# A change to a kernel

A Trainium2 kernel in Tile for eight cores. Each change is traced through the code before it is run; then its result is given, and at the end why.

## The inputs

From the reference program:

~~~python
D_MODEL = 1024
BATCH = 1
SEQ = 256
DEPTH = 2
HEAD_DIM = 64
D_MIX = D_MODEL
DN_HEADS = 6
DN_WIDTH = DN_HEADS * HEAD_DIM
FX_HEADS = 6
FX_WIDTH = FX_HEADS * HEAD_DIM
POOL_GROUPS = 4
POOL_WIDTH = D_MIX - DN_WIDTH - FX_WIDTH
POOL_GROUP_DIM = POOL_WIDTH // POOL_GROUPS
POOL_WINDOWS = (2, 4, 8, 16)
CONV_WIDTH = 4
DN_CHUNK = 64
FX_BLOCK = 128
D_FF = 2816
N_EXPERTS = 8
TOP_K = 2
D_FF_EXPERT = 1536
N_DENSE = (DEPTH + 1) // 2
N_MOE = DEPTH // 2
EPS = 1e-6
N_IN = 4 * DN_WIDTH + 2 * DN_HEADS + 3 * FX_WIDTH + FX_HEADS + POOL_WIDTH
kernel_name = 'hybrid_deltanet_fox_pool_moe'
F32 = jnp.float32
_drawn_inputs = setup_float32
def setup_float32(seed: int = 0) -> dict:
    key = jax.random.key(0)
    ks = list(jax.random.split(key, 32))
    counter = [0]
    def nk():
        counter[0] += 1
        return ks[counter[0] - 1]
    def nrm(shape, scale):
        return scale * jax.random.normal(nk(), shape, F32)
    def gain(shape):
        return 1.0 + nrm(shape, 0.05)
    L = DEPTH
    x = nrm((BATCH, SEQ, D_MODEL), 1.0)
    norm1 = gain((L, D_MODEL))
    w_in = nrm((L, D_MODEL, N_IN), D_MODEL ** -0.5)
    dn_conv = nrm((L, CONV_WIDTH, 3 * DN_WIDTH), CONV_WIDTH ** -0.5)
    dn_a_log = jnp.log(jax.random.uniform(nk(), (L, DN_HEADS), F32, 1.0, 16.0))
    dt0 = jnp.exp(jax.random.uniform(nk(), (L, DN_HEADS), F32, math.log(1e-3), math.log(1e-1)))
    dn_dt_bias = dt0 + jnp.log(-jnp.expm1(-dt0))
    dn_onorm = gain((L, HEAD_DIM))
    fx_qnorm = gain((L, HEAD_DIM))
    fx_knorm = gain((L, HEAD_DIM))
    fx_f_bias = 2.0 + nrm((L, FX_HEADS), 0.5)
    pool_w = nrm((L, POOL_GROUPS, POOL_GROUP_DIM, POOL_GROUP_DIM), POOL_GROUP_DIM ** -0.5)
    pool_scale = 1.0 + nrm((L, POOL_WIDTH), 0.1)
    w_out = nrm((L, D_MIX, D_MODEL), 0.5 * D_MIX ** -0.5)
    norm2 = gain((L, D_MODEL))
    ffn_gate = nrm((N_DENSE, D_MODEL, D_FF), D_MODEL ** -0.5)
    ffn_up = nrm((N_DENSE, D_MODEL, D_FF), D_MODEL ** -0.5)
    ffn_down = nrm((N_DENSE, D_FF, D_MODEL), 0.5 * D_FF ** -0.5)
    router = nrm((N_MOE, D_MODEL, N_EXPERTS), D_MODEL ** -0.5)
    moe_gate = nrm((N_MOE, N_EXPERTS, D_MODEL, D_FF_EXPERT), D_MODEL ** -0.5)
    moe_up = nrm((N_MOE, N_EXPERTS, D_MODEL, D_FF_EXPERT), D_MODEL ** -0.5)
    moe_down = nrm((N_MOE, N_EXPERTS, D_FF_EXPERT, D_MODEL), 0.5 * D_FF_EXPERT ** -0.5)
    return {'x': x, 'norm1': norm1, 'w_in': w_in, 'dn_conv': dn_conv, 'dn_a_log': dn_a_log,
            'dn_dt_bias': dn_dt_bias, 'dn_onorm': dn_onorm, 'fx_qnorm': fx_qnorm, 'fx_knorm': fx_knorm,
            'fx_f_bias': fx_f_bias, 'pool_w': pool_w, 'pool_scale': pool_scale, 'w_out': w_out,
            'norm2': norm2, 'ffn_gate': ffn_gate, 'ffn_up': ffn_up, 'ffn_down': ffn_down,
            'router': router, 'moe_gate': moe_gate, 'moe_up': moe_up, 'moe_down': moe_down}
def setup_float32(seed=0):
    import zlib
    import numpy as np
    out = dict(_drawn_inputs(seed))
    spreads = {}
    factors = {'fx_qnorm': 3.781, 'fx_knorm': 3.669}
    for name, (base, spread) in spreads.items():
        noise = np.random.default_rng([zlib.crc32(name.encode()), seed]).standard_normal(out[name].shape)
        drawn = base * np.exp(spread * noise) if base else spread * noise
        out[name] = __import__('jax').numpy.asarray(drawn.astype(out[name].dtype))
    for name, factor in factors.items():
        out[name] = (out[name] * factor).astype(out[name].dtype)
    return out
def setup_inputs():
    return {k: jnp.asarray(v).astype(jnp.bfloat16) for k, v in setup_float32(0).items()}
~~~

## The kernel

This version passes the check below. Parts that the changes do not touch are left out, as marked.

~~~python
import contextlib
import concourse.bass as bass
from concourse import mybir
F32 = mybir.dt.float32
BF = mybir.dt.bfloat16
I32 = mybir.dt.int32
AF = mybir.ActivationFunctionType
OP = mybir.AluOpType
AX = mybir.AxisListType
ET = mybir.EngineType
GROUPS = [list(range(8))]
AX8 = ("core_a", "core_b", "hbm")
EPS = 1e-6
NEG = -1.0e30
CLAMP = 40.0
LNEXP = "natural_log_exp_and_others"
def input_shard_spec():
    return {
        "w_out": (None, None, AX8),
        "ffn_gate": (None, None, AX8),
        "ffn_up": (None, None, AX8),
        "ffn_down": (None, AX8, None),
        "router": (None, AX8, None),
        "moe_gate": (None, AX8, None, None),
        "moe_up": (None, AX8, None, None),
        "moe_down": (None, AX8, None, None),
    }
def kernel(tc, ins, outs):
    nc = tc.nc
    with (
        tc.sbuf_pool(name="const", bufs=1) as cp,
        tc.sbuf_pool(name="work", bufs=1) as wp,
        tc.psum_pool(name="psum", bufs=2) as pp,
        nc.allow_low_precision("bf16 operands with fp32 accumulation"),
    ):
        with tc.manual_schedule(engines={ET.PE, ET.Activation, ET.DVE, ET.Pool}):
            _body(tc, nc, ins, outs[0], cp, wp, pp)
def _body(tc, nc, ins, out, cp, wp, pp):
    V, A, G, PE, SP = nc.vector, nc.scalar, nc.gpsimd, nc.tensor, nc.sync
    mm = PE.matmul
    def ct(shape, dt, name):
        return cp.tile(shape, dt, name=name)
    def wt(shape, dt, name, bufs=1):
        return wp.tile(shape, dt, name=name, tag=name, bufs=bufs)
    def ps(tag, shape, dt=F32):
        return pp.tile(shape, dt, name="ps_" + tag, tag=tag, bufs=1 if tag in ("c0", "c1") else 2)
    def rng(v, lo, hi):
        return nc.s_assert_within(v, lo, hi, skip_runtime_bounds_check_because="function of the core index in range(8)")
    def off(eng):
        pid = eng.partition_id()
        is6 = rng(eng.snap((pid * 43) >> 8), 0, 1)
        is7 = rng(eng.snap((pid + 1) >> 3), 0, 1)
        h = rng(eng.snap(pid - is6 - is7), 0, 5)
        return pid, is6, is7, h
    def spin(n, rhs=None, tag="pj"):
        w = 512 if rhs is None else 256
        p = ps(tag, [128, 512])
        for i in range(n):
            mm(p[:, 0:w], lhsT=warm[:, 0:128], rhs=warm[:] if rhs is None else rhs,
               start=True, stop=True)
# ... lines 61 to 64 left out
    A.dma_start(out=stg0[:], in_=ins["norm1"][0].rearrange("(k p) -> k p", p=128))
    A.preload_act_table_set(LNEXP)
    xtok = cp.tile([128, 2, 1024], BF, name="xtok", tag="ag", bufs=3)
    xsrc = ins["x"][0].rearrange("(b p) f -> p b f", p=128)
    for b in range(2):
        SP.dma_start(out=xtok[:, b, :], in_=xsrc[:, b, :])
    W3, W4 = [], []
    for l in range(2):
        W3.append(cp.tile([128, 8, 3, 128], BF, name=f"W3_{l}", tag=f"W3_{l}"))
# ... lines 74 to 76 left out
    def load_wab(l, e):
        e.dma_start(out=wab[:, l, :, 0:12], in_=wv[l][:, :, 1536:1548])
        e.dma_start(out=wab[:, l, :, 12:18], in_=wv[l][:, :, 2700:2706])
    load_wab(0, A)
    pb3 = ct([70, 3, 12], BF, "pb3")
    def load_pb3():
      for j, nm in enumerate(("dn_dt_bias", "dn_a_log", "fx_f_bias")):
        SP.dma_start(out=pb3[64:70, j, :], in_=ins[nm].rearrange("l h -> (l h)").unsqueeze(0).to_broadcast([6, 12]))
    pid, is6, is7, h = off(SP)
    def load_w3(l, b):
        if b == 0:
            o1 = h * 64 + is6 * (2706 - 320) + is7 * 128
            o2 = h * 64 + 1548 + is6 * (2770 - 1868) + is7 * 128
        else:
            o1 = h * 64 + 384 * b
            o2 = h * 64 + 1548 + 384 * b
        SP.dma_start(out=W3[l][:, :, b, 0:64], in_=wv[l][:, :, bass.ds(rng(SP.snap(o1), 0, 2898), 64)])
        SP.dma_start(out=W3[l][:, :, b, 64:128], in_=wv[l][:, :, bass.ds(rng(SP.snap(o2), 0, 2898), 64)])
    def load_w4(l):
        SP.dma_start(out=W4[l][:, :, 0:64], in_=wv[l][:, :, bass.ds(h * 64 + 1152, 64)])
# ... lines 97 to 101 left out
    SP.dma_start(out=stgA[0:8, :], in_=cv[:, 0, bass.ds(h * 64, 64)])
    SP.dma_start(out=stgA[8:16, :], in_=cv[:, 1, bass.ds(h * 64, 64)])
    SP.dma_start(out=stgA[16:24, :], in_=cv[:, 2, bass.ds(h * 64, 64)])
# ... lines 105 to 109 left out
    SP.dma_start(out=stag[0:2, 64:128], in_=ins["fx_qnorm"][:, :])
    SP.dma_start(out=stag[2:4, 64:128], in_=ins["fx_knorm"][:, :])
    SP.dma_start(out=stag[4:6, 0:64], in_=ins["dn_onorm"][:, :])
    SP.dma_start(out=stag[6:8, :], in_=ins["pool_scale"][:, bass.ds(is7 * 128, 128)])
    SP.dma_start(out=stag[8:10, :], in_=ins["norm1"][:, bass.ds(pid * 128, 128)])
    SP.dma_start(out=stag[10:12, :], in_=ins["norm2"][:, bass.ds(pid * 128, 128)])
    pw0 = ct([128, 2, 64], BF, "pw0")
    SP.dma_start(out=pw0[:], in_=ins["pool_w"][:, bass.ds(is7 * 2, 2)].rearrange("l g c d -> (g c) l d"))
    Wrb = ct([128, 8], BF, "Wrb")
    SP.dma_start(out=Wrb[:], in_=ins["router"][0])
    Wo = ct([128, 2, 8, 128], BF, "Wo")
    def load_wo(l):
        wo = ins["w_out"][l]
        SP.dma_start(out=Wo[0:64, l, 0:6, :], in_=wo[0:384, :].rearrange("(k p) c -> p k c", p=64))
        SP.dma_start(out=Wo[64:128, l, 0:6, :], in_=wo[384:768, :].rearrange("(k p) c -> p k c", p=64))
        SP.dma_start(out=Wo[:, l, 6:8, :], in_=wo[768:1024, :].rearrange("(k p) c -> p k c", p=128))
# ... lines 126 to 129 left out
    SP.dma_start(out=Wg[:], in_=ins["ffn_gate"][0].rearrange("(k p) c -> p k c", p=128))
    SP.dma_start(out=Wu[:], in_=ins["ffn_up"][0].rearrange("(k p) c -> p k c", p=128))
    SP.dma_start(out=Wd[:, 0:2, :], in_=ins["ffn_down"][0, 0:256, :].rearrange("(k p) c -> p k c", p=128))
    SP.dma_start(out=Wd[0:96, 2, :], in_=ins["ffn_down"][0, 256:352, :])
# ... lines 134 to 140 left out
    Md = ct([128, 12, 1024], BF, "Md")
# ... lines 142 to 144 left out
    def load_moe(k):
        SP.dma_start(out=Mg[:, k:k + 2, :], in_=mg[:, k:k + 2, :])
        SP.dma_start(out=Mu[:, k:k + 2, :], in_=mu[:, k:k + 2, :])
    SP.dma_start(out=Mg[:, 0:2, :], in_=mg[:, 0:2, :])
    def load_moe_mid():
        V.memset(Mg[0:1, 2:6:2, 0:1], 0.0)
        V.memset(Mu[0:1, 2:6:2, 0:1], 0.0)
        load_moe(2)
        load_moe(4)
    def load_moe_rest():
        V.memset(Mg[0:1, 6, 0:1], 0.0)
        V.memset(Mu[0:1, 0:8:6, 0:1], 0.0)
        V.memset(Md[0:1, 0:12:4, 0:1], 0.0)
        SP.dma_start(out=Mu[:, 0:2, :], in_=mu[:, 0:2, :])
        load_moe(6)
        for k in range(0, 12, 4):
            SP.dma_start(out=Md[:, k:k + 4, :], in_=md[:, k:k + 4, :])
# ... lines 162 to 168 left out
    R = slice(64, 70)
# ... lines 170 to 177 left out
    TLF = ct([128, 128], F32, "TLF")
# ... lines 179 to 206 left out
    ident = ct([128, 128], BF, "ident")
    V.tensor_scalar(ident[:], io_i[:], io_pf[:], None, OP.is_equal)
    identf = ct([128, 128], F32, "identf")
# ... lines 210 to 219 left out
    def ecol(i):
        return e6[R, i:i + 1]
    rc_ = ct([70, 16], F32, "rc_")
    def rcol(i):
        return rc_[R, i:i + 1]
# ... lines 225 to 244 left out
    def rsqrt(o, i, scale=1.0, post=-0.5):
        A.activation(o, i, AF.Ln, bias=epst[0:o.shape[0], :], scale=scale)
        A.activation(o, o, AF.Exp, scale=post)
    xT0 = cp.tile([128, 8, 256], BF, name="xT0", tag="ag", bufs=3)
    gT = ct([128, 8], F32, "gT")
    pg0 = ps("pj", [128, 8], BF)
    PE.transpose(pg0[:], stg0[:], ident[0:8, 0:8])
    V.tensor_copy(gT[:], pg0[:])
    junk = cp.tile([128, 8, 128], BF, name="junk", tag="agh", bufs=4)
# ... lines 254 to 257 left out
    for q, tag in enumerate(("c0", "c1", "fx", "pj")):
        px = ps(tag, [128, 2, 256], BF)
        for b in range(2):
            for k in range(2):
                PE.transpose(px[:, k, 128 * b:128 * b + 128],
                             xtok[:, b, (2 * q + k) * 128:(2 * q + k + 1) * 128], ident[:])
        for k in range(2):
            kk = 2 * q + k
            if kk not in (3, 5, 7):
                V.tensor_scalar(xT0[:, kk, :], px[:, k, :], gT[:, kk:kk + 1], None, OP.mult)
            else:
                A.activation(xT0[:, kk, :], px[:, k, :], AF.Copy, scale=gT[:, kk:kk + 1])
    def w4_cols(l):
        for j, (c0, s0) in enumerate(((hv, 0), (hv + 6, 1), (hv + 12, 2))):
            V.tensor_copy(W4[l][:, :, 64 + s0:70:3], wab[:, l, :, bass.ds(c0, 1)].to_broadcast([128, 8, 2]))
    spin(2)
    w4_cols(0)
    dg = wt([128, 2, 128], F32, "dg")
    for b in range(2):
        V.tensor_scalar(dg[:, b, :], identf[:], ss0[:, b:b + 1], 16.0 * 1024, OP.mult, OP.mult)
    pr0 = ps("fx", [128, 256])
    for b in range(2):
        mm(pr0[:, 128 * b:128 * b + 128], lhsT=onesr[:], rhs=dg[:, b, :], start=True, stop=True)
    r0 = wt([128, 256], F32, "r")
    A.copy(r0[:], pr0[:])
    def first_r():
        return r0
    win = ct([128, 1], F32, "win")
    ic16 = ct([128, 16], F32, "ic16")
# ... lines 287 to 289 left out
    V.tensor_scalar(rc_[R, 4:6], pt6[R, 0:2], rcol(0), None, OP.mult)
    V.scalar_tensor_tensor(rc_[R, 4:6], pt6[R, 4:6], rcol(10), rc_[R, 4:6], OP.mult, OP.add)
    V.tensor_scalar(win[:], sel[:, 1:2], 2.0, 2.0, OP.mult, OP.add)
    V.scalar_tensor_tensor(win[:], sel[:, 2:3], 4.0, win[:], OP.mult, OP.add)
    V.scalar_tensor_tensor(win[:], sel[:, 3:4], 8.0, win[:], OP.mult, OP.add)
    V.tensor_scalar(ic16[:], io_i[:, 0:16], 1.0, win[:], OP.add, OP.min)
    V.reciprocal(ic16[:], ic16[:])
    ea = ct([70, 2], F32, "ea")
    A.activation(ea[R, :], pt6[R, 2:4], AF.Exp)
    def rscales():
        for l in range(2):
            G.tensor_scalar(rcol(11 + l), ea[R, l:l + 1], ecol(0), -1.0, OP.mult, OP.mult)
            G.tensor_scalar(rcol(6 + l), ea[R, l:l + 1], ecol(3), -1.0, OP.mult, OP.mult)
            G.tensor_tensor(rcol(6 + l), rcol(6 + l), fb[R, :], OP.add)
    lmask = ct([128, 3, 128], BF, "lmask")
    for i, b in enumerate((2, 16)):
        vi = wt([128, 128], F32, "vi", 2)
        G.iota(vi[:], pattern=[[1, 128 // b], [0, b]], base=0, channel_multiplier=0,
               allow_small_or_imprecise_dtypes=True)
        G.tensor_scalar(lmask[:, 2 - 2 * i, :], vi[:], jf[:, i:i + 1], None, OP.is_equal)
    G.tensor_tensor(lmask[:, 1, :], lmask[:, 0, :], lmask[:, 2, :], OP.subtract)
    same16 = wt([128, 128], BF, "same16")
    G.tensor_copy(same16[:], lmask[:, 0, :])
    G.tensor_tensor(lmask[:, 0, :], ident[:], lmask[:, 2, :], OP.subtract)
    G.tensor_scalar(lmask[:, 2, :], same16[:], -1.0, 1.0, OP.mult, OP.add)
    cdiag = ct([64, 24, 64], BF, "cdiag")
    sA_ = ct([64, 24], F32, "sA_")
    def conv_cols():
        p = ps("c1", [64, 24], BF)
        PE.transpose(p[:], stgA[:], ident[0:24, 0:24])
        A.copy(sA_[:], p[:])
    def conv_diags(l):
        for b in (1, 0, 2):
            r = b * 8 + l * 4
            G.tensor_tensor(cdiag[:, r:r + 4, :], ident[0:64, 0:64].unsqueeze(1).to_broadcast([64, 4, 64]),
                            sA_[:, r:r + 4].unsqueeze(2).to_broadcast([64, 4, 64]), OP.mult)
    sT = ct([128, 12], F32, "sT")
    pls_ = ct([128, 2], F32, "pls_")
# ... lines 328 to 331 left out
    def pool_consts():
        G.tensor_copy(icnt[:], ic16[:, 15:16].to_broadcast([128, 256]))
        G.tensor_copy(icnt[:, 0:16], ic16[:])
    def late_params():
        p = ps("pj", [128, 12], BF)
        PE.transpose(p[:], stag[0:12, :], ident[0:12, 0:12])
        A.copy(sT[:], p[:])
        G.tensor_scalar(sT[:, 0:2], sT[:, 0:2], 0.125, None, OP.mult)
        G.tensor_scalar(onq[:], sT[0:64, 4:6], hsel[0:64, :], None, OP.mult)
        G.tensor_scalar(pls_[:], sT[:, 6:8], psel[:], None, OP.mult)
    def residual():
        pr = ps("c0", [128, 256])
        for b in range(2):
            mm(pr[:, b * 128:(b + 1) * 128], lhsT=xtok[:, b, bass.ds(pidp * 128, 128)], rhs=ident[:],
               start=True, stop=True)
        A.copy(res0[:], pr[:])
    io1 = ct([128, 128], F32, "io1")
    tri = ct([128, 128], BF, "tri")
    onesb = ct([128, 128], BF, "onesb")
    Wr = ct([128, 8], F32, "Wr")
    def moe_consts():
        G.tensor_scalar(io1[:], io_i[:], 1.0, None, OP.add)
        G.tensor_scalar(tri[:], io_i[:], io_pf[:], None, OP.is_ge)
        G.memset(onesb[:], 1.0)
        G.tensor_copy(Wr[:], Wrb[:])
    def exchange(sends, name):
        with multi([d for d, *_ in sends]) as send:
            for d, src, kind, pat in sends:
                send(d, src, kind, pat)
    @contextlib.contextmanager
    def multi(dsts):
        with tc.collective(replica_groups=GROUPS, shared_outs=[d[:] for d in dsts], sems=len(dsts)) as cc:
            sems, pend = list(cc.sems), []
            def send(d, src, kind, pat):
                sem = sems.pop(0)
                inc = cc.remote_dma_broadcast_einops(d[:], src, remote_sem=sem, **{kind: pat})
                pend.append((sem, inc, d))
            def wait():
                for sem, inc, d in pend:
                    cc.wait_inc(sem, inc, acquire=[d[:]])
                pend.clear()
            send.wait = wait
            yield send
            wait()
    def agtile(name):
        return cp.tile([128, 8, 256], BF, name=name, tag="ag", bufs=3)
    def allgather(src, name):
        dst = agtile(name)
        exchange([(dst, src, "repeat", "R p f -> S p R f")], name)
        return dst
    def share_x(res, gcol, name):
        xs = wt([128, 256], BF, "xs")
        V.tensor_scalar(xs[:], res[:], gcol, None, OP.mult)
        sq = wt([128, 256], BF, "sqs")
        A.activation(sq[:], res[:], AF.Square)
        p = ps("fx", [16, 256])
        mm(p[:], lhsT=ones16[:], rhs=sq[:], start=True, stop=True)
        ssr = wt([16, 256], BF, "ssr")
        V.tensor_copy(ssr[:], p[:])
        spin(3)
        spin(8, xs[:])
        dst = agtile(name)
        ssa = wt([128, 256], BF, "ssa")
        exchange([(dst, xs[:], "repeat", "R p f -> S p R f"),
                  (ssa, ssr[:], "repeat", "R p f -> S (R p) f")], name)
        return dst, ssa
    def row_rms(ssa):
        p = ps("fx", [128, 256])
        mm(p[:], lhsT=onesh[:], rhs=ssa[:], start=True, stop=True)
        r = wt([128, 256], F32, "r")
        rsqrt(r[:], p[:])
        return r
    D = slice(0, 64)
    H = slice(64, 128)
    JB = ((0, 256, 0), (256, 128, 128))
    def mixer(l, xT, rfun):
        pad = wt([128, 3, 260], BF, "pad")
        G.memset(pad[:, :, 0:4], 0.0)
        p4 = ps("pj", [70, 256])
        for k in range(8):
            if l and k == 4:
                r = rfun()
            mm(p4[:], lhsT=W4[l][:, k, :], rhs=xT[:, k, :], start=(k == 0), stop=(k == 7))
# ... lines 415 to 426 left out
        sz = wt([64, 256], F32, "sz")
        G.tensor_scalar(sz[:], t4[D, :], -CLAMP, None, OP.max)
        gz = wt([64, 256], F32, "gz")
        qk = wt([128, 2, 256], BF, "qk")
        vT = wt([128, 256], BF, "vT")
        val = wt([70, 256], F32, "val")
        XR, XL, XLb = (xrow[:, i, :] for i in range(3))
        pj = {}
        def proj(b, tag):
            pj[b] = ps(tag, [128, 256])
            for k in range(8):
                mm(pj[b][:], lhsT=W3[l][:, k, b, :], rhs=xT[:, k, :], start=(k == 0), stop=(k == 7))
        def scaled(b):
            V.tensor_tensor(pad[:, b, 4:260], pj[b][:], r[:], OP.mult)
        pc = {}
        sk = wt([64, 256], F32, "sk")
        sv = wt([64, 256], F32, "sv")
        sq = wt([64, 256], F32, "sq")
        def conv(b, tag):
            pc[b] = ps(tag, [64, 256])
            for tau in range(4):
                mm(pc[b][:], lhsT=cdiag[:, b * 8 + l * 4 + tau, :], rhs=pad[D, b, 1 + tau:257 + tau],
                   start=(tau == 0), stop=(tau == 3))
        def sig(t, i, src=None):
            A.activation(t, t if src is None else src, AF.Ln if i == 1 else AF.Exp, **(
                dict(bias=1.0) if i == 1 else dict(scale=-1.0)))
        def clamped(t, b):
            V.tensor_scalar(t, pc[b][:], -CLAMP, None, OP.max)
        sig(sz[:], 0)
        proj(1, "pj")
        scaled(1)
        G.tensor_copy(qk[H, 1, :], pad[H, 1, 4:260])
        V.tensor_scalar(rx[R, :], t4[R, :], rcol(2), rcol(4 + l), OP.mult, OP.add)
        proj(0, "c0")
        conv(1, "fx")
        scaled(0)
        G.tensor_copy(qk[H, 0, :], pad[H, 0, 4:260])
# ... lines 464 to 466 left out
        for i in range(3):
            sig(sk[:], i)
        V.scalar_tensor_tensor(rx[R, :], rx[R, :], 0.0, ra[R, :], OP.max, OP.add)
        V.tensor_tensor_scan(val[R, :], keep[R, :], rx[R, :], 0.0, OP.mult, OP.add)
        proj(2, "c1")
        conv(0, "sx")
        A.activation(XR[R, :], val[R, :], AF.Identity, scale=rcol(6 + l), bias=rcol(8))
        sig(sz[:], 1)
        V.tensor_scalar(XLb[R, :], val[R, :], rcol(11 + l), rcol(15), OP.mult, OP.add)
        sqk = wt([128, 2, 256], BF, "sqk")
        V.tensor_tensor(qk[D, 1, :], sk[:], pc[1][:], OP.mult)
        V.tensor_tensor(sqk[:, 1, :], qk[:, 1, :], qk[:, 1, :], OP.mult)
        scaled(2)
        V.tensor_scalar(XL[R, :], val[R, :], rcol(11 + l), rcol(9), OP.mult, OP.add)
        A.activation(sq[:], pc[0][:], AF.Relu, bias=clampt[D, :])
        if l == 0:
            late_params()
            pool_consts()
        Z = 16
# ... lines 486 to 490 left out
        G.memset(sA[:, 0:1], 0.0)
        G.tensor_tensor(sA[:, 1:], xp[:, 1:], xp[:, 0:Z + 255], OP.add)
        for w, c in ((2, 1), (4, 2), (8, 3)):
            G.tensor_tensor(tA[:, w:], sA[:, 0:Z + 256 - w], sel[:, c:c + 1].to_broadcast([128, Z + 256 - w]), OP.mult)
            G.tensor_tensor(sA[:, w:], sA[:, w:], tA[:, w:], OP.add)
            if w == 2:
                G.tensor_copy(vT[H], pad[H, 2, 4:260])
# ... lines 498 to 500 left out
        def expo_mat(x_, lhs, js=(0, 1)):
            for j in js:
                c0, n, i0 = JB[j]
                mm(x_[:, c0:c0 + n], lhsT=lhs[:, 128 * j:128 * j + 128], rhs=XR[:, i0:i0 + n], start=True, stop=False)
                mm(x_[:, c0:c0 + 128], lhsT=ident[:], rhs=mP[:], start=False, stop=True)
        EA = wt([128, 512], BF, "EA")
        EP = wt([128, 384], BF, "EP")
        rn = wt([128, 2, 256], F32, "rn")
        qn = wt([128, 2, 256], BF, "qn")
        spin(2 if l else 4, tag="c0")
        pn1 = ps("pj", [128, 256])
        mm(pn1[:], lhsT=bd[:], rhs=sqk[:, 1, :], start=True, stop=True)
        XA = ps("c0", [128, 512])
        expo_mat(XA, XLb)
        conv(2, "fx")
        rsqrt(rn[:, 1, :], pn1[:])
        A.activation(EA[:, 0:384], XA[:, 0:384], AF.Exp)
        V.scalar_tensor_tensor(qn[:, 1, :], qk[:, 1, :], sT[:, 2 + l:3 + l], rn[:, 1, :], OP.mult, OP.mult)
        XP = ps("fx", [128, 512])
        KK = ps("pj", [128, 512])
        for j, (c0, n, i0) in enumerate(JB):
            mm(KK[:, c0:c0 + n], lhsT=qn[D, 1, 128 * j:128 * j + 128], rhs=qn[D, 1, i0:i0 + n], start=True, stop=True)
        A.activation(sq[:], sq[:], AF.Exp, scale=-1.0, bias=clampt[D, :])
        sig(sq[:], 1)
# ... lines 525 to 527 left out
        def diag(t):
            return t.rearrange("p (a b) -> p a b", a=2)[:, :, 0:128]
        def lm(i):
            return lmask[:, i, :].unsqueeze(1).to_broadcast([128, 2, 128])
        Sl = wt([128, 3, 2, 128], BF, "Sl")
        EA0 = wt([128, 2, 128], BF, "EA0")
        V.tensor_tensor(EA0[:], diag(EA[:]), lm(0), OP.mult)
        V.tensor_tensor(Sl[:, 0], diag(KK[:]), EA0[:], OP.mult)
        S = wt([128, 2, 256], BF, "S")
        Sf = S[:].rearrange("p a b -> p (a b)")
        V.scalar_tensor_tensor(Sf[:, 0:384], KK[:, 0:384], -1.0, EA[:, 0:384], OP.mult, OP.mult)
        def masked(i):
            V.tensor_tensor(Sl[:, i], S[:, :, 0:128], lm(i), OP.mult)
# ... lines 541 to 544 left out
        PT = wt([128, 2, 256], BF, "PT")
# ... lines 546 to 552 left out
        FT = wt([128, 3, 128], BF, "FT")
# ... lines 554 to 558 left out
        def scores(qb, early):
            n = 128 * (qb + 1)
            if early:
                sc[qb] = ps("sx", [128, 256])
                mm(sc[qb][:, 0:n], lhsT=TLF[:], rhs=XR[:, 0:n], start=True, stop=False)
                mm(sc[qb][:, n - 128:n], lhsT=ident[:], rhs=mF[:], start=False, stop=False)
            else:
                mm(sc[qb][:, 0:n], lhsT=qn[H, 0, 128 * qb:128 * qb + 128], rhs=qn[H, 1, 0:n], start=False, stop=True)
        def rowmax(qb):
            n = 128 * (qb + 1)
            V.tensor_reduce(nmx[:, qb:qb + 1], sc[qb][:, 0:n], AX.X, OP.max, negate=True)
        def expo(qb):
            n = 128 * (qb + 1)
            A.activation(pe[:, qb, 0:n], sc[qb][:, 0:n], AF.Exp, bias=nmx[:, qb:qb + 1], accum_out=rs[:, qb:qb + 1])
        def norm(qb):
            V.reciprocal(rs[:, qb:qb + 1], rs[:, qb:qb + 1])
            V.tensor_scalar(rd[:, qb, :], ident[:], rs[:, qb:qb + 1], None, OP.mult)
        def after_0():
            V.tensor_tensor(qk[D, 0, :], sq[:], pc[0][:], OP.mult)
            V.tensor_tensor(sqk[:, 0, :], qk[:, 0, :], qk[:, 0, :], OP.mult)
            sig(sv[:], 1)
            sig(sz[:], 2)
            G.tensor_tensor(gz[:], sz[:], t4[D, :], OP.mult)
            expo_mat(XP, XL, (0,))
            pb = ps("pj", [128, 2])
            for j in range(2):
                mm(pb[:, j:j + 1], lhsT=XR[:, 128 * j:128 * j + 128], rhs=bcol[:], start=True, stop=True)
            st["pb"] = pb
        def after_a1():
            pn0 = ps("pj", [128, 256])
            mm(pn0[:], lhsT=bd[:], rhs=sqk[:, 0, :], start=True, stop=True)
            sig(sv[:], 2)
            A.activation(beta[:], st["pb"][:], AF.Exp)
            A.activation(rn[:, 0, :], pn0[:], AF.Ln, bias=epst[:])
            masked(2)
        def after_b1():
            V.tensor_tensor(vT[D], sv[:], pc[2][:], OP.mult)
            expo_mat(XP, XL, (1,))
            A.activation(rn[:, 0, :], rn[:, 0, :], AF.Exp, scale=-0.5)
            p = ps("pj", [128, 128], BF)
            PE.transpose(p[:], S[:, 0, 128:256], ident[:])
            V.tensor_copy(L10[:], p[:])
        def after_c1():
            V.scalar_tensor_tensor(qn[:, 0, :], qk[:, 0, :], sT[:, l:l + 1], rn[:, 0, :], OP.mult, OP.mult)
            A.activation(EP[:], XP[:, 0:384], AF.Exp)
            ptv = ps("pj", [128, 2, 128], BF)
            for j in range(2):
                PE.transpose(ptv[:, j, :], vT[:, 128 * j:128 * j + 128], ident[:])
            st["ptv"] = ptv
            scores(0, True)
        def after_d1():
            scores(1, False)
            for j in range(2):
                V.tensor_scalar(Rv[:, j, :], st["ptv"][:, j, 0:64], beta[:, j:j + 1], None, OP.mult)
            A.copy(Vf[:], st["ptv"][:, :, 64:128])
        def after_a2():
            scores(0, False)
            QK = ps("pj", [128, 512])
            for j, (c0, n, i0) in enumerate(JB):
                mm(QK[:, c0:c0 + n], lhsT=qn[D, 1, 128 * j:128 * j + 128], rhs=qn[D, 0, i0:i0 + n],
                   start=True, stop=True)
            rowmax(1)
            V.tensor_tensor(PT[:, 1, 0:128], QK[:, 256:384], EP[:, 256:384], OP.mult)
            st["QK"] = QK
        def after_b2():
            expo(1)
            rowmax(0)
            V.tensor_tensor(PT[:, 0, :], st["QK"][:, 0:256], EP[:, 0:256], OP.mult)
            st["py"] = ps("pj", [128, 256])
            mm(st["py"][:], lhsT=pw[:, l, :], rhs=yp[:], start=True, stop=True)
        def after_c2():
            expo(0)
            norm(1)
        def after_d2():
            A.activation(plm[:], st["py"][:], AF.Copy, scale=pls_[:, l:l + 1])
        def stage(n, build, name, bufs=1):
            out_ = []
            for d in range(2):
                p = ps(f"c{d}", [128, n, 128])
                build(p, d)
                t = wt([128, n, 128], BF, f"{name}{d}", bufs)
                (V.tensor_copy if d == 0 else A.copy)(t[:], p[:])
                out_.append(t)
            for _ in range(2):
                mm(XP[:, 384:512], lhsT=warm[:, 0:128], rhs=warm[:, 0:128], start=True, stop=True)
            return out_
        def acc(o, *terms):
            for i, (a_, b_) in enumerate(terms):
                mm(o, lhsT=a_, rhs=b_, start=(i == 0), stop=(i == len(terms) - 1))
        I_ = ident[:]
        masked(1)
        scores(1, True)
        def b0(p, d):
            acc(p[:, 1, :], (I_, I_), (Sl[:, 0, d, :], I_))
            acc(p[:, 0, :], (I_, I_), (I_, Sl[:, 0, d, :]))
        T = stage(2, b0, "xy", 2)
        after_0()
        for g, hooks in ((1, (after_a1, after_b1, after_c1, after_d1)), (2, (after_a2, after_b2, after_c2, after_d2))):
            def ba(p, d):
                acc(p[:, 0, :], (Sl[:, g, d, :], T[d][:, 1, :]))
                acc(p[:, 1, :], (T[d][:, 1, :], Sl[:, g, d, :]))
            E1 = stage(2, ba, "e")
            hooks[0]()
            def bb(p, d):
                e, et = E1[d][:, 0, :], E1[d][:, 1, :]
                acc(p[:, 0, :], (et, e))
                acc(p[:, 1, :], (e, et))
                acc(p[:, 2, :], (I_, T[d][:, 0, :]), (e, T[d][:, 0, :]))
            E2 = stage(3, bb, "f")
            hooks[1]()
            def bc(p, d):
                e, et, ft = (E2[d][:, i, :] for i in range(3))
                acc(p[:, 0, :], (et, e))
                acc(p[:, 1, :], (I_, ft), (e, ft))
            E4 = stage(2, bc, "g")
            hooks[2]()
            def bd_(p, d):
                e, gt = E4[d][:, 0, :], E4[d][:, 1, :]
                acc(p[:, 0, :], (I_, gt), (e, gt))
                if g == 1:
                    acc(p[:, 1, :], (gt, I_), (gt, e))
            T = stage(2 if g == 1 else 1, bd_, "xy" if g == 1 else "xz", 2 if g == 1 else 1)
            hooks[3]()
        def fox0():
            ppt = ps("fx", [128, 3, 128])
            for i, (qb, k0) in enumerate(((0, 0), (1, 0), (1, 128))):
                mm(ppt[:, i, :], lhsT=pe[:, qb, k0:k0 + 128], rhs=rd[:, qb, :], start=True, stop=True)
            V.tensor_copy(FT[:], ppt[:])
        def fox():
            pf = ps("fx", [128, 256])
            mm(pf[H, :], lhsT=Vf[:, 0, :], rhs=FT[:, 0:2, :].rearrange("p a b -> p (a b)"), start=True, stop=False)
            mm(pf[H, 128:256], lhsT=Vf[:, 1, :], rhs=FT[:, 2, :], start=False, stop=True)
            st["pf"] = pf
        U = wt([128, 2, 64], BF, "U")
        pu = ps("c0", [128, 64])
        mm(pu[:], lhsT=T[0][:, 0, :], rhs=Rv[:, 0, :], start=True, stop=True)
        V.tensor_copy(U[:, 0, :], pu[:])
        norm(0)
        pw_ = ps("c1", [128, 128])
        mm(pw_[:], lhsT=L10[:], rhs=T[1][:, 0, :], start=True, stop=True)
        WT = wt([128, 128], BF, "WT")
        A.copy(WT[:], pw_[:])
        pu = ps("c0", [128, 64])
        mm(pu[:], lhsT=T[1][:, 0, :], rhs=Rv[:, 1, :], start=True, stop=False)
        mm(pu[:], lhsT=WT[:], rhs=U[:, 0, :], start=False, stop=True)
        V.tensor_copy(U[:, 1, :], pu[:])
        fox0()
        pos_ = [ps("pj", [64, 128]) for _ in range(2)]
        mm(pos_[0][:], lhsT=U[:, 0, :], rhs=PT[:, 0, 0:128], start=True, stop=True)
        mm(pos_[1][:], lhsT=U[:, 0, :], rhs=PT[:, 0, 128:256], start=True, stop=False)
        osq = wt([64, 256], BF, "osq")
        og = wt([64, 256], F32, "sk")
        rno = wt([70, 256], F32, "ra")[0:64, :]
        pn2 = [ps(t, [64, 128]) for t in ("c0", "c1")]
        A.activation(osq[:, 0:128], pos_[0][:], AF.Square)
        mm(pos_[1][:], lhsT=U[:, 1, :], rhs=PT[:, 1, 0:128], start=False, stop=True)
        mm(pn2[0][:], lhsT=bd2[:], rhs=osq[:, 0:128], start=True, stop=True)
        A.activation(osq[:, 128:256], pos_[1][:], AF.Square)
        mm(pn2[1][:], lhsT=bd2[:], rhs=osq[:, 128:256], start=True, stop=True)
        fox()
        th = [slice(0, 128), slice(128, 256)]
        for b in range(2):
            A.activation(rno[:, th[b]], pn2[b][:], AF.Ln, bias=epst[0:64])
        for b in range(2):
            A.activation(rno[:, th[b]], rno[:, th[b]], AF.Exp, scale=nhsel[D, :])
        for b in range(2):
            V.scalar_tensor_tensor(og[:, th[b]], pos_[b][:], onq[:, l:l + 1], gz[:, th[b]], OP.mult, OP.mult)
            V.tensor_tensor(og[:, th[b]], og[:, th[b]], plm[D, th[b]], OP.add)
        V.scalar_tensor_tensor(snd[H], st["pf"][H], hsel[H], plm[H], OP.mult, OP.add)
        for b in range(2):
            V.tensor_tensor(snd[D, th[b]], og[:, th[b]], rno[:, th[b]], OP.mult)
        spin(6)
        spin(6, snd[:])
        return snd
    def wout(l, o, res, name):
        p = ps("c0", [128, 256])
        for k in range(8):
            mm(p[:], lhsT=Wo[:, l, k, :], rhs=o[:, k, :], start=(k == 0), stop=(k == 7))
        nres = ct([128, 256], F32, name)
        V.tensor_tensor(nres[:], p[:], res[:], OP.add)
        return nres
    snd = mixer(0, xT0, first_r)
    residual()
    o = allgather(snd[:], "o0")
    res1 = wout(0, o, res0, "res1")
    xT, ssa = share_x(res1, sT[:, 10:11], "xg1")
    moe_consts()
    hid = wt([128, 3, 256], BF, "hid")
    c0 = 0
    r = None
    for j, n in enumerate((128, 128, 96)):
        pg = ps("pj", [128, 256])
        pu = ps("sx", [128, 256])
        for k in range(8):
            mm(pg[0:n], lhsT=Wg[:, k, c0:c0 + n], rhs=xT[:, k, :], start=(k == 0), stop=(k == 7))
        if r is None:
            r = row_rms(ssa)
            A.preload_act_table_set("silu_and_others")
        for k in range(8):
            mm(pu[0:n], lhsT=Wu[:, k, c0:c0 + n], rhs=xT[:, k, :], start=(k == 0), stop=(k == 7))
        if j == 0:
            load_moe_mid()
        g = wt([128, 256], F32, "g", 2)
        V.tensor_tensor(g[0:n], pg[0:n], r[0:n], OP.mult)
        e = wt([128, 256], BF, "e", 2)
        A.activation(e[0:n], g[0:n], AF.Silu)
        u = wt([128, 256], BF, "u", 2)
        V.tensor_tensor(u[0:n], pu[0:n], r[0:n], OP.mult)
        V.tensor_tensor(hid[0:n, j, :], e[0:n], u[0:n], OP.mult)
        c0 += n
    A.preload_act_table_set(LNEXP)
    res2 = ct([128, 256], F32, "res2")
    parts = [cp.tile([128, 8, 128], BF, name=f"part{t}", tag="agh", bufs=4) for t in range(2)]
    rcs = [cp.tile([128, 8, 128], BF, name=f"rc0{t}", tag="agh", bufs=4) for t in range(2)]
    pds = {}
    def down(t, c0, js):
        if js[0] == 0:
            pds[t, c0] = ps({(0, 0): "c1", (0, 4): "fx", (1, 0): "pj", (1, 4): "sx"}[t, c0], [128, 4, 128])
        for j in js:
            n = (128, 128, 96)[j]
            for c in range(4):
                mm(pds[t, c0][:, c, :], lhsT=Wd[0:n, j, 128 * (c0 + c):128 * (c0 + c) + 128],
                   rhs=hid[0:n, j, 128 * t:128 * t + 128], start=(j == 0 and c == 0), stop=(j == 2 and c == 3))
    with multi(rcs) as send:
        down(0, 0, (0, 1))
        down(0, 4, (0, 1))
        down(1, 0, (0, 1))
        for t in range(2):
            down(t, 0, (2,))
            A.copy(parts[t][:, 0:4, :], pds[t, 0][:])
            down(t, 4, (0, 1, 2) if t else (2,))
            V.tensor_copy(parts[t][:, 4:6, :], pds[t, 4][:, 0:2, :])
            A.copy(parts[t][:, 6:8, :], pds[t, 4][:, 2:4, :])
            send(rcs[t], parts[t][:], "rearrange", "R p S f -> S p R f")
    w4_cols(1)
    conv_diags(1)
    spin(6)
    for t in range(2):
        p = ps(("c0", "c1")[t], [128, 128])
        for k in range(8):
            mm(p[:], lhsT=ident[:], rhs=rcs[t][:, k, :], start=(k == 0), stop=(k == 7))
        V.tensor_tensor(res2[:, 128 * t:128 * t + 128], p[:], res1[:, 128 * t:128 * t + 128], OP.add)
    xT, ssa = share_x(res2, sT[:, 9:10], "xg2")
    snd = mixer(1, xT, lambda: row_rms(ssa))
    o = allgather(snd[:], "o1")
    res3 = wout(1, o, res2, "res3")
    CAP = 96
    xgf = ct([128, 256], F32, "xgf")
    V.tensor_scalar(xgf[:], res3[:], sT[:, 11:12], None, OP.mult)
    xgb = wt([128, 256], BF, "xs")
    V.tensor_copy(xgb[:], xgf[:])
    sq3 = wt([128, 256], F32, "sq3")
    A.activation(sq3[:], res3[:], AF.Square)
    spin(5)
    pls = ps("pj", [128, 2, 9])
    for b in range(2):
        mm(pls[:, b, 0:8], lhsT=xgf[:, 128 * b:128 * b + 128], rhs=Wr[:], start=True, stop=True)
        mm(pls[:, b, 8:9], lhsT=sq3[:, 128 * b:128 * b + 128], rhs=onesr[:, 0:1], start=True, stop=True)
    lgs = wt([128, 2, 9], F32, "lgs")
    A.copy(lgs[:], pls[:])
    l6 = ct([128, 8, 18], F32, "l6")
    x6 = cp.tile([128, 8, 2, 128], BF, name="x6", tag="ag", bufs=3)
    with multi([l6, x6]) as send:
        send(l6, lgs[:].rearrange("p a b -> p (a b)"), "repeat", "R p f -> S p R f")
        ptx = ps("c1", [128, 2, 128], BF)
        for b in range(2):
            PE.transpose(ptx[:, b, :], xgb[:, 128 * b:128 * b + 128], ident[:])
        xs3 = wt([128, 2, 128], BF, "xs3")
        V.tensor_copy(xs3[:], ptx[:])
        send(x6, xs3[:], "repeat", "R p b f -> S p R b f")
        spin(5)
    lgt = ct([128, 2, 9], F32, "lgt")
    V.tensor_reduce(lgt[:].rearrange("p a b -> p (a b)"), l6[:].rearrange("p r f -> p f r"), AX.X, OP.add)
    rcl = ct([128, 2], F32, "rcl")
    A.activation(rcl[:].unsqueeze(2), lgt[:, :, 8:9], AF.Ln, bias=epst[:], scale=16.0)
    A.activation(rcl[:], rcl[:], AF.Exp, scale=-0.5)
    m8 = ct([128, 2, 8], F32, "m8")
    for b in range(2):
        V.max(m8[:, b, :], lgt[:, b, 0:8])
    mine = ct([128, 2, 1], F32, "mine")
    V.tensor_copy(mine[:], lgt[:, :, bass.ds(pidv, 1)])
    inm = ct([128, 2], F32, "inm")
    V.tensor_tensor(inm[:].unsqueeze(2), mine[:], m8[:, :, 1:2], OP.is_ge)
    inb = ct([128, 2], BF, "inb")
    V.tensor_copy(inb[:], inm[:])
    pcs = ps("fx", [128, 3])
    mm(pcs[:, 0:1], lhsT=tri[:], rhs=inb[:, 0:1], start=True, stop=True)
    mm(pcs[:, 1:2], lhsT=tri[:], rhs=inb[:, 1:2], start=True, stop=False)
    mm(pcs[:, 1:2], lhsT=onesb[:], rhs=inb[:, 0:1], start=False, stop=True)
    mm(pcs[:, 2:3], lhsT=onesb[:], rhs=inb[:, 0:1], start=True, stop=False)
    mm(pcs[:, 2:3], lhsT=onesb[:], rhs=inb[:, 1:2], start=False, stop=True)
    spin(3)
    pos = ct([128, 2], F32, "pos")
    V.tensor_copy(pos[:], pcs[:, 0:2])
    cnt = ct([1, 1], I32, "cnt")
    V.tensor_copy(cnt[:], pcs[0:1, 2:3])
    mr = ct([128, 2], F32, "mr")
    V.tensor_tensor(mr[:], inm[:], rcl[:], OP.mult)
    d3 = ct([128, 2, 2], F32, "d3")
    den = ct([128, 2, 1], F32, "den")
    gate = ct([128, 2], F32, "gate")
    late = cp.tile([128, 8, 3, 128], BF, name="late", tag="W3_0")
    latef = late[:].rearrange("p a b c -> p (a b c)")
    over = []
    resT = ct([128, 256], F32, "resT")
    def token_major():
        prt = ps("fx", [128, 2, 128])
        for b in range(2):
            mm(prt[:, b, :], lhsT=res3[:, 128 * b:128 * b + 128], rhs=identf[:], start=True, stop=True)
        A.copy(resT[:], prt[:].rearrange("p a b -> p (a b)"))
    def gates():
        V.tensor_tensor(d3[:, :, 0:1], mine[:], m8[:, :, 0:1], OP.subtract)
        V.tensor_tensor(d3[:, :, 1:2], m8[:, :, 1:2], m8[:, :, 0:1], OP.subtract)
        for b in range(2):
            A.activation(d3[:, b, :], d3[:, b, :], AF.Exp, scale=rcl[:, b:b + 1])
        V.tensor_scalar(den[:], d3[:, :, 1:2], 1.0, None, OP.add)
        V.reciprocal(den[:], den[:])
        V.tensor_tensor(gate[:].unsqueeze(2), d3[:, :, 0:1], den[:], OP.mult)
        V.tensor_tensor(gate[:], gate[:], inm[:], OP.mult)
    def expert(base):
        po_ = pos
        if base:
            po_ = wt([128, 2], F32, "posb")
            V.tensor_scalar(po_[:], pos[:], -float(base), None, OP.add)
        Pm = wt([128, 2, CAP], BF, "Pm")
        for b in range(2):
            V.tensor_scalar(Pm[:, b, :], io1[:, 0:CAP], po_[:, b:b + 1], mr[:, b:b + 1], OP.is_equal, OP.mult)
        xgs = wt([128, 8, CAP], BF, "xgs")
        for q in range(2):
            p = ps(("pj", "sx")[q], [128, 4, CAP])
            for k in range(4):
                for b in range(2):
                    mm(p[:, k, :], lhsT=x6[:, 4 * q + k, b, :], rhs=Pm[:, b, :], start=(b == 0), stop=(b == 1))
            (A.copy if q else V.tensor_copy)(xgs[:, 4 * q:4 * q + 4, :], p[:])
        if not base:
            gates()
        A.preload_act_table_set("silu_and_others")
        Pg = wt([128, 2, CAP], BF, "Pg")
        for b in range(2):
            V.tensor_scalar(Pg[:, b, :], io1[:, 0:CAP], po_[:, b:b + 1], gate[:, b:b + 1], OP.is_equal, OP.mult)
        PgT = wt([CAP, 2, 128], BF, "PgT")
        hm = latef[:, 0:12 * CAP].rearrange("p (a b) -> p a b", a=12)
        ym = latef[:, 1536:2560]
        for j in range(0, 12, 2):
            pg = ps("pj", [128, 2, CAP])
            pu = ps("sx", [128, 2, CAP])
            for w_, p in ((Mg, pg), (Mu, pu)):
                for i in range(2):
                    for k in range(8):
                        mm(p[:, i, :], lhsT=w_[:, k, 128 * (j + i):128 * (j + i) + 128], rhs=xgs[:, k, :],
                           start=(k == 0), stop=(k == 7))
            e = wt([128, 2, CAP], BF, "em", 2)
            A.activation(e[:], pg[:], AF.Silu)
            V.tensor_tensor(hm[:, j:j + 2, :], pu[:], e[:], OP.mult)
            if j == 4:
                ppg = ps("fx", [CAP, 2, 128], BF)
                for b in range(2):
                    PE.transpose(ppg[:, b, :], Pg[:, b, :], ident[:])
                V.tensor_copy(PgT[:], ppg[:])
                if not base:
                    token_major()
                    over.append(nc.values_load(cnt[0:1, 0:1], engines=[ET.PE, ET.Activation, ET.DVE, ET.Pool, ET.SP],
                                               min_val=0, max_val=256))
        for q in range(2):
            p = ps(("c1", "fx")[q], [CAP, 512])
            for j in range(12):
                mm(p[:], lhsT=hm[:, j, :], rhs=Md[:, j, 512 * q:512 * q + 512], start=(j == 0), stop=(j == 11))
            if q:
                A.copy(ym[0:CAP, 512:768], p[:, 0:256])
                V.tensor_copy(ym[0:CAP, 768:1024], p[:, 256:512])
            else:
                V.tensor_copy(ym[0:CAP, 0:512], p[:])
        for b in range(2):
            pq = []
            for q in range(2):
                p = ps(("pj", "sx")[q], [128, 4, 128])
                mm(p[:].rearrange("p a b -> p (a b)"), lhsT=PgT[:, b, :], rhs=ym[0:CAP, 512 * q:512 * q + 512],
                   start=True, stop=True)
                pq.append(p)
            yield pq
    pms = [cp.tile([128, 8, 128], BF, name=f"pm{b}", tag="agh", bufs=4) for b in range(2)]
    rcs = [cp.tile([128, 8, 128], BF, name=f"rc1{b}", tag="agh", bufs=4) for b in range(2)]
    fin = ct([128, 2, 128], BF, "fin")
    fo_t = cp.tile([128, 8, 3, 128], BF, name="fo_t", tag="W3_1")
    fo_f = fo_t[:].rearrange("p a b c -> p (a b c)")
    fos = [fo_f[:, 1024 * b:1024 * b + 1024].rearrange("p (k c) -> p k c", k=8) for b in range(2)]
    with multi(rcs + fos) as send:
        for b, pq in enumerate(expert(0)):
            V.tensor_copy(pms[b][:, 0:4, :], pq[0][:])
            A.copy(pms[b][:, 4:8, :], pq[1][:])
        with tc.If(over[0] > CAP):
            for base in (CAP, 2 * CAP):
                for b, pq in enumerate(expert(base)):
                    for q in range(2):
                        V.tensor_tensor(pms[b][:, 4 * q:4 * q + 4, :], pq[q][:], pms[b][:, 4 * q:4 * q + 4, :], OP.add)
        for b in range(2):
            send(rcs[b], pms[b][:], "rearrange", "R p S f -> S p R f")
        send.wait()
        for b in range(2):
            p = ps(("c1", "fx")[b], [128, 128])
            for k in range(8):
                mm(p[:], lhsT=ident[:], rhs=rcs[b][:, k, :], start=(k == 0), stop=(k == 7))
            V.tensor_tensor(fin[:, b, :], p[:], resT[:, 128 * b:128 * b + 128], OP.add)
            send(fos[b], fin[:, b, :], "repeat", "R p f -> S p R f")
    for b in range(2):
        SP.dma_start(out=out[0, 128 * b:128 * b + 128, :], in_=fos[b][:].rearrange("p k c -> p (k c)"))
~~~

## The check

Each version is built for the chip and then run in the instruction-level simulator with its race detector on. The run must end, and the outputs must be finite and agree with the reference within bounds. A version can fail by a data race, a semaphore race, a deadlock, NaN or inf, wrong values, a read of memory that it has not written, or a refusal by the build. The simulator fills memory that was never written with NaN and refuses most reads of bytes that still belong to an earlier tile. Tile gives a tile its slot at its first write; tiles of one tag take their slots in the order in which the code first writes them, while other ready work may be reordered; a deadlock over slots is found when the kernel is built. The race detector takes semaphore waits and drains, with what follows from them, as order. Queue order serves between TensorE's matmuls and transposes, except in the row-tile case below; on another engine it does not order a compute instruction's write after an earlier compute instruction's read, whatever the distance. It also counts as data races, when nothing orders them, two engines on one PSUM bank and 32-partition quadrant, reads included; two matmuls from different row tiles of one tiling mode into one bank and quadrant; and two Pool instructions in which different Q7 cores both read or both write the same 16 partitions, the cores being counted from each operand's start partition. A wait on an engine's compute instruction covers its earlier compute instructions. Most reads of SBUF or PSUM bytes last written under another tensor's name are refused, padding included.

## Change 1, to the kernel above

~~~diff
--- before.py
+++ after.py
@@ -739,6 +739,7 @@
         return nres
     snd = mixer(0, xT0, first_r)
     residual()
+    spin(4)
     o = allgather(snd[:], "o0")
     res1 = wout(0, o, res0, "res1")
     xT, ssa = share_x(res1, sT[:, 10:11], "xg1")
@@ -841,17 +842,15 @@
     V.tensor_tensor(inm[:].unsqueeze(2), mine[:], m8[:, :, 1:2], OP.is_ge)
     inb = ct([128, 2], BF, "inb")
     V.tensor_copy(inb[:], inm[:])
-    pcs = ps("fx", [128, 3])
+    pcs = ps("fx", [128, 2])
     mm(pcs[:, 0:1], lhsT=tri[:], rhs=inb[:, 0:1], start=True, stop=True)
     mm(pcs[:, 1:2], lhsT=tri[:], rhs=inb[:, 1:2], start=True, stop=False)
     mm(pcs[:, 1:2], lhsT=onesb[:], rhs=inb[:, 0:1], start=False, stop=True)
-    mm(pcs[:, 2:3], lhsT=onesb[:], rhs=inb[:, 0:1], start=True, stop=False)
-    mm(pcs[:, 2:3], lhsT=onesb[:], rhs=inb[:, 1:2], start=False, stop=True)
     spin(3)
     pos = ct([128, 2], F32, "pos")
     V.tensor_copy(pos[:], pcs[:, 0:2])
     cnt = ct([1, 1], I32, "cnt")
-    V.tensor_copy(cnt[:], pcs[0:1, 2:3])
+    in8 = ct([128, 2, 8], BF, "in8")
     mr = ct([128, 2], F32, "mr")
     V.tensor_tensor(mr[:], inm[:], rcl[:], OP.mult)
     d3 = ct([128, 2, 2], F32, "d3")
@@ -860,12 +859,14 @@
     late = cp.tile([128, 8, 3, 128], BF, name="late", tag="W3_0")
     latef = late[:].rearrange("p a b c -> p (a b c)")
     over = []
-    resT = ct([128, 256], F32, "resT")
-    def token_major():
-        prt = ps("fx", [128, 2, 128])
-        for b in range(2):
-            mm(prt[:, b, :], lhsT=res3[:, 128 * b:128 * b + 128], rhs=identf[:], start=True, stop=True)
-        A.copy(resT[:], prt[:].rearrange("p a b -> p (a b)"))
+    cntf = ct([1, 1], F32, "cntf")
+    def crowd():
+        V.tensor_tensor(in8[:], lgt[:, :, 0:8], m8[:, :, 1:2].to_broadcast([128, 2, 8]), OP.is_ge)
+        pc8 = ps("fx", [128, 8])
+        for b in range(2):
+            mm(pc8[:], lhsT=onesb[:], rhs=in8[:, b, :], start=(b == 0), stop=(b == 1))
+        V.tensor_reduce(cntf[:], pc8[0:1, :], AX.X, OP.max)
+        V.tensor_copy(cnt[:], cntf[:])
     def gates():
         V.tensor_tensor(d3[:, :, 0:1], mine[:], m8[:, :, 0:1], OP.subtract)
         V.tensor_tensor(d3[:, :, 1:2], m8[:, :, 1:2], m8[:, :, 0:1], OP.subtract)
@@ -875,7 +876,13 @@
         V.reciprocal(den[:], den[:])
         V.tensor_tensor(gate[:].unsqueeze(2), d3[:, :, 0:1], den[:], OP.mult)
         V.tensor_tensor(gate[:], gate[:], inm[:], OP.mult)
-    def expert(base):
+    pga = cp.tile([CAP, 8, 2, 128], BF, name="pga", tag="ag", bufs=3)
+    rcs = [cp.tile([CAP, 8, 64], BF, name=f"rc1{h}", tag="agh", bufs=4) for h in range(2)]
+    fin = ct([128, 2, 128], BF, "fin")
+    fo_t = cp.tile([128, 8, 3, 128], BF, name="fo_t", tag="W3_1")
+    fo_f = fo_t[:].rearrange("p a b c -> p (a b c)")
+    fos = [fo_f[:, 1024 * b:1024 * b + 1024].rearrange("p (k c) -> p k c", k=8) for b in range(2)]
+    def expert(base, send):
         po_ = pos
         if base:
             po_ = wt([128, 2], F32, "posb")
@@ -915,50 +922,47 @@
                 for b in range(2):
                     PE.transpose(ppg[:, b, :], Pg[:, b, :], ident[:])
                 V.tensor_copy(PgT[:], ppg[:])
+                send(pga, PgT[:], "repeat", "R p b f -> S p R b f")
                 if not base:
-                    token_major()
+                    crowd()
                     over.append(nc.values_load(cnt[0:1, 0:1], engines=[ET.PE, ET.Activation, ET.DVE, ET.Pool, ET.SP],
                                                min_val=0, max_val=256))
-        for q in range(2):
-            p = ps(("c1", "fx")[q], [CAP, 512])
+        yv = ym[0:CAP, :].rearrange("p (h s f) -> p h s f", h=2, s=8)
+        for h, s0, n, tag in ((0, 0, 8, "c1"), (1, 0, 4, "fx"), (1, 4, 4, "c0")):
+            p = ps(tag, [CAP, n, 64])
             for j in range(12):
-                mm(p[:], lhsT=hm[:, j, :], rhs=Md[:, j, 512 * q:512 * q + 512], start=(j == 0), stop=(j == 11))
-            if q:
-                A.copy(ym[0:CAP, 512:768], p[:, 0:256])
-                V.tensor_copy(ym[0:CAP, 768:1024], p[:, 256:512])
-            else:
-                V.tensor_copy(ym[0:CAP, 0:512], p[:])
-        for b in range(2):
-            pq = []
-            for q in range(2):
-                p = ps(("pj", "sx")[q], [128, 4, 128])
-                mm(p[:].rearrange("p a b -> p (a b)"), lhsT=PgT[:, b, :], rhs=ym[0:CAP, 512 * q:512 * q + 512],
-                   start=True, stop=True)
-                pq.append(p)
-            yield pq
-    pms = [cp.tile([128, 8, 128], BF, name=f"pm{b}", tag="agh", bufs=4) for b in range(2)]
-    rcs = [cp.tile([128, 8, 128], BF, name=f"rc1{b}", tag="agh", bufs=4) for b in range(2)]
-    fin = ct([128, 2, 128], BF, "fin")
-    fo_t = cp.tile([128, 8, 3, 128], BF, name="fo_t", tag="W3_1")
-    fo_f = fo_t[:].rearrange("p a b c -> p (a b c)")
-    fos = [fo_f[:, 1024 * b:1024 * b + 1024].rearrange("p (k c) -> p k c", k=8) for b in range(2)]
-    with multi(rcs + fos) as send:
-        for b, pq in enumerate(expert(0)):
-            V.tensor_copy(pms[b][:, 0:4, :], pq[0][:])
-            A.copy(pms[b][:, 4:8, :], pq[1][:])
-        with tc.If(over[0] > CAP):
-            for base in (CAP, 2 * CAP):
-                for b, pq in enumerate(expert(base)):
-                    for q in range(2):
-                        V.tensor_tensor(pms[b][:, 4 * q:4 * q + 4, :], pq[q][:], pms[b][:, 4 * q:4 * q + 4, :], OP.add)
-        for b in range(2):
-            send(rcs[b], pms[b][:], "rearrange", "R p S f -> S p R f")
-        send.wait()
-        for b in range(2):
-            p = ps(("c1", "fx")[b], [128, 128])
-            for k in range(8):
-                mm(p[:], lhsT=ident[:], rhs=rcs[b][:, k, :], start=(k == 0), stop=(k == 7))
-            V.tensor_tensor(fin[:, b, :], p[:], resT[:, 128 * b:128 * b + 128], OP.add)
+                mm(p[:], lhsT=hm[:, j, :],
+                   rhs=Md[:, j, :].rearrange("p (s h f) -> p h s f", s=8, h=2)[:, h, s0:s0 + n, :],
+                   start=(j == 0), stop=(j == 11))
+            (A.copy if h else V.tensor_copy)(yv[:, h, s0:s0 + n, :], p[:])
+            if s0 + n == 8:
+                send(rcs[h], yv[:, h], "rearrange", "R p S f -> S p R f")
+        po = [ps(t, [128, 128]) for t in ("pj", "sx")]
+        for b in range(2):
+            if not base:
+                mm(po[b][:], lhsT=res3[:, 128 * b:128 * b + 128], rhs=identf[:], start=True, stop=False)
+        for h in range(2):
+            for b in range(2):
+                for e_ in range(8):
+                    mm(po[b][:, 64 * h:64 * h + 64], lhsT=pga[:, e_, b, :], rhs=rcs[h][:, e_, :],
+                       start=(base > 0 and e_ == 0), stop=(e_ == 7))
+        return po
+    def store():
+        for b in range(2):
+            SP.dma_start(out=out[0, 128 * b:128 * b + 128, :], in_=fos[b][:].rearrange("p k c -> p (k c)"))
+    with multi([pga] + rcs + fos) as send:
+        po = expert(0, send)
+        for b in range(2):
+            (V.tensor_copy if b else A.copy)(fin[:, b, :], po[b][:])
             send(fos[b], fin[:, b, :], "repeat", "R p f -> S p R f")
-    for b in range(2):
-        SP.dma_start(out=out[0, 128 * b:128 * b + 128, :], in_=fos[b][:].rearrange("p k c -> p (k c)"))
+    store()
+    with tc.If(over[0] > CAP):
+        for base in (CAP, 2 * CAP):
+            with multi([pga] + rcs) as send:
+                po = expert(base, send)
+                for b in range(2):
+                    V.tensor_tensor(fin[:, b, :], po[b][:], fin[:, b, :], OP.add)
+        with multi(fos) as send:
+            for b in range(2):
+                send(fos[b], fin[:, b, :], "repeat", "R p f -> S p R f")
+        store()
~~~

### Trace

1. Hunks in order.
 - `spin(4)` after `residual()`: four 512-column matmuls into a "pj" PSUM tile.
 - `pcs` shrinks from [128, 3] to [128, 2]; two matmuls and the old write of `cnt` go; new `in8` [128, 2, 8] BF.
 - `token_major`/`resT` go; `crowd` and `cntf` arrive, using "fx" PSUM tile `pc8` [128, 8] and writing `cnt`.
 - New `pga` [96, 8, 2, 128] in tag "ag"; `rcs` become two [96, 8, 64] tiles in "agh"; `fin`, `fo_t` and `fos` move up; `expert(base, send)` takes a sender.
 - In `expert`: `send(pga, ...)` at j == 4; `crowd()`; the down product in "c1", "fx", "c0"; `send(rcs[h], ...)`; `po` in "pj" and "sx", fed from `res3`, `pga` and `rcs`.
 - The driver: one `multi([pga] + rcs + fos)` with five semaphores; `store()`; an `If` holding further collectives. `pms`, the old rearranging sends and `send.wait()` go.

2. `spin(4)`. `pos_` fills both "pj" slots, then `spin(6)` and `spin(6, snd[:])` replace them, so `spin(4)` takes the first spin's slot. Only TensorE wrote there since, and the Trainium skill's PSUM page says matmuls start and complete in program order. Its operand `warm` was read by earlier spins. Nothing reads the result. Closed.

3. `pcs` is read only by `V.tensor_copy(pos[:], pcs[:, 0:2])`. Column 1 opens with `start=True`, clearing the bank's bits but not column 0's data, and column 0 is complete by then. Closed.

4. `crowd`. `in8` compares `lgt[:, :, 0:8]` with `m8[:, :, 1:2]` broadcast to [128, 2, 8]; both are written before `expert`. `onesb` times `in8` over b = 0, 1 gives eight counts of at most 256 on every partition. The reduce reads `pc8[0:1, :]` (one PSUM input) and writes `cntf` [1, 1]; `cnt` is then I32, before `values_load`. Could cores disagree on the branch? Each builds `lgt` from the same gathered `l6`, by the same reduction, and the maximum spans all experts, so they agree. The "fx" ring runs pcs, ppg, pc8, p; each reuse follows a finished reader. Closed.

5. Pools. "ag" first-write order: xtok, xT0, o0, xg1, xg2, o1, x6, pga. `pga` replaces `xg2`, last read in mixer 1, while `x6` keeps its own slot. At 8·2·128·2 = 4096 B it fits. "agh": junk 0, part1 2, rc00 3; rc10 and rc11 are 1024 B each. `resT` (1 KiB) is gone. No space fault.

6. Down product. Columns of `Md` split as s·128 + h·64 + f. Trip one writes 8·64 = 512 fp32 columns, exactly one bank; trips two and three write 256 each in "fx" and "c0". Copies put them at `yv[:, h, s0:s0+n, :]`, and a send leaves when `s0 + n == 8`: after trip one for h = 0 and after trip three for h = 1. `yv[:, h]` is [96, 8, 64], and "R p S f -> S p R f" gives core S its 64 columns from every R, matching `rcs[h]`. Arithmetic holds.

7. `po` accumulation, base 0. `mm(po[b][:], lhsT=res3[...], rhs=identf[:], start=True, stop=False)` sets the bits of all 128 columns; the later matmuls have `start=False`, hence add. For h = 0, e_ = 0..7 adds into columns 0..63; for h = 1, into 64..127. The two b use different banks. For base > 0 the h = 1 start clears bits after h = 0 is complete, and the data stays. By the bits alone, the values would be right if the operands had arrived.

8. Who writes those operands? `pga` and `rcs` are filled only by `cc.remote_dma_broadcast_einops(d[:], src, remote_sem=sem, ...)`, run by all eight cores. Arrival is taken only by `cc.wait_inc(sem, inc, acquire=[d[:]])`, inside `wait()`. `send` merely appends to `pend`. `wait()` runs after `yield send`, when the `with` body ends, or at an explicit `send.wait()`.

9. Is there an explicit wait in `expert`? The sequence is `send(pga, PgT[:], ...)`, three `send(...)`-free later j trips, the down product, `send(rcs[0], ...)`, `send(rcs[1], ...)`, then `po` and
 `mm(po[b][:, 64 * h:64 * h + 64], lhsT=pga[:, e_, b, :], rhs=rcs[h][:, e_, :], ...)`.
 No wait lies between. The only `send.wait()` of the file was deleted with the old driver, and the new hunk has none. With five destinations, the waits on all five semaphores come after the `fos` sends, hence after these reads in program order.

10. Could something else order the reads? First trip, h = 0, b = 0, e_ = 0: core 3, say, reads block 0 of `pga` and of `rcs[0]`, written by core 0's DMA. A dependency on core 3's own send can at most show that core 3's transfer is done; it says nothing of core 0. The DMA page of the Trainium skill says that data counts as landed only once the full semaphore increment has arrived. No TensorE wait on the remote semaphore precedes the read. Middle trip e_ = 4 and last trip h = 1, b = 1, e_ = 7 are alike. The reads are unordered against seven peers' writes.

11. What shows first? `pga` was sent at j == 4; j = 6, 8, 10 (32 matmuls each) and 36 down matmuls follow, so its bytes have probably landed when the first `po` matmul reads it, and the write-read pair is then an unordered access. `rcs[1]` is read only a few short matmuls after its send, against a DMA fixed cost near 2 µs per that page; those reads may meet bytes of `part1` in slot 2, which would be refused as another tile's data. Both come from the same missing wait. The earlier operand points to the race.

12. Remaining driver. `fin` is copied from `po` by ScalarE for b = 0 and VectorE for b = 1, after its matmuls; `fos` are read by `store()` after the `with` has ended, so those are acquired. Inside the `If`, `expert` again reads `pga` and `rcs` before the wait, the same gap. Whether the builder accepts a collective inside `If` rests on unseen code; no finding.

13. Weighing. The indices, slots and branch agreement close. The certain fault, on every schedule, is the read of `pga` and `rcs` before `wait_inc`, since `send.wait()` was removed. Ranked: first an unordered read against remote DMA writes, reported as a data race; second, the same reads meeting stale bytes of the slot's earlier tile. The forecast is a data race.

Verdict before the run: it fails with a data race (chance of passing: 4 in 100).

### Result

The version failed with a data race.

~~~text
concourse.bass_interp.WorkerRaceCondition: Worker process crashed during simulation: 1 (exit code 1), 5 (exit code 1), 6 (exit code 1), 7 (exit code 1)
Worker 1 raised bass_rust.RaceCondition: Multi-core race on pga_1546: prior op issued by core 0, current op issued by core 0 (detected on core 0)
READ(pga_1546) without proper synchronization with prior op WRITE(pga_1546) that updates collective_2_88 to 20, but this READ only waited on collective_2_88 >= 16.
Prior Instruction I-1705 :  PL RemoteDMABroadcastHostgenTriggerAnt wait:S[monotonic_255]>=R[Pool_monotonic_255_cnt] out=[dt.bfloat16@pga_1546_set:[[2048, 96], [1, 2048]]] in=[dt.bfloat16@PgT_1589_set:[[256, 96], [1, 256]]] contiguous_bytes=512 remote_sem=103 remote_sem_name=collective_2_88 local_sem_update=SyncUpdate(sync_type='semaphore', id=122, ant_name='DMAHOSTGEN1_88', update_mode='sem-add-imm', update_value=16, update_reg=None) src_stride_d=0 src_stride_i=262144 src_stride_j=0 dst_stride_s=512 dst_stride_i=262144 dst_stride_j=0 dim_i=96 dim_j=1 dst_shared=False cce=0 cce_dtype=0 replica_ [cut]
Current Instruction I-3896 :  PE Ldweights wait:S[DMAHOSTGEN0_88]>=80 in=[dt.bfloat16@pga_1546_set:[[2048, 96], [1, 128]]] tile_size=(128, 128) tile_position=(0, 0)  layer=timed_kernel
Prior Instruction Traceback:
File "kernel.py", line 37, in kernel
_body(tc, nc, ins, outs[0], cp, wp, pp)
File "kernel.py", line 954, in _body
po = expert(0, send)
File "kernel.py", line 925, in expert
send(pga, PgT[:], "repeat", "R p b f -> S p R b f")
File "kernel.py", line 367, in send
inc = cc.remote_dma_broadcast_einops(d[:], src, remote_sem=sem, **{kind: pat})
~~~

## Why change 1 failed

Another version passed the same check. Against the failing version (the hunks that bear on the fault; one other is left out):

~~~diff
--- before.py
+++ after.py
@@ -937,14 +937,16 @@
             (A.copy if h else V.tensor_copy)(yv[:, h, s0:s0 + n, :], p[:])
             if s0 + n == 8:
                 send(rcs[h], yv[:, h], "rearrange", "R p S f -> S p R f")
-        po = [ps(t, [128, 128]) for t in ("pj", "sx")]
-        for b in range(2):
+        send.wait()
+        po = {(b, h): ps(("pj", "sx")[b], [128, 64]) for b in range(2) for h in range(2)}
+        for b, h in po:
             if not base:
-                mm(po[b][:], lhsT=res3[:, 128 * b:128 * b + 128], rhs=identf[:], start=True, stop=False)
+                mm(po[b, h][:], lhsT=res3[:, 128 * b:128 * b + 128], rhs=identf[:, 64 * h:64 * h + 64],
+                   start=True, stop=False)
         for h in range(2):
             for b in range(2):
                 for e_ in range(8):
-                    mm(po[b][:, 64 * h:64 * h + 64], lhsT=pga[:, e_, b, :], rhs=rcs[h][:, e_, :],
+                    mm(po[b, h][:], lhsT=pga[:, e_, b, :], rhs=rcs[h][:, e_, :],
                        start=(base > 0 and e_ == 0), stop=(e_ == 7))
         return po
     def store():
~~~

In the printed helper, `send` only starts a push and appends to `pend`; `cc.wait_inc(sem, inc, acquire=[d[:]])` runs in `wait()`, at the end of the `with` body. The change deleted the `send.wait()` and moved the consuming matmuls into `expert`, before that end. This `wait_inc` holds no engine itself: this core's later reads and writes of the acquired buffer wait for the count, earlier ones do not, so the reads of `pga` and `rcs` before it do not wait for these pushes to arrive.

The message names the write I-1705, `send(pga, PgT[:], ...)`, and the read I-3896, an `Ldweights` of `pga` (likely `pga[:, 0, 0, :]`). Each sender adds 2, so this use should carry `collective_2_88` from 16 to 32; the write takes it to 20. The read is covered only to 16, likely an earlier use, and its wait is on `DMAHOSTGEN0_88`, whereas the write updates `DMAHOSTGEN1_88`.

The DMA page gives the rule behind this: data has landed only at the full count. The repair's `send.wait()` before the `po` matmuls cures it for `pga` and both `rcs`. Splitting `po` into four tiles has no bearing on this race; the wait alone was not run.

On a chip this harms too: no wait in the printed code covers arrival, so TensorE can multiply bytes that have not landed.

The trace in hindsight. Steps 8 to 10 decided it: sends without a wait before the `po` reads.
Step 10's "unordered against seven peers' writes" is short: the named write was issued by core 0, the reading core, so all eight senders count.
Step 5's "part1 2, rc00 3" is false, and step 11's "bytes of `part1` in slot 2" falls with it.
Step 11's "a few short matmuls" is 18: two from `res3`, sixteen for h = 0.
The stale-byte reads of step 11 and the gap inside `If` of step 12 are covered by the passing version's `send.wait()`. Step 12's doubt whether the builder accepts a collective inside `If` is settled by the failing run itself, which was built and reached the simulation.

To carry over. When a change moves the consumer of a remote push inside the block whose exit declares the arrival count, check that an explicit wait on every received buffer stands before the first read.
